# A change to a kernel

A Trainium2 kernel in raw Bass. Each change is traced through the code before it is run; then its result is given, and at the end why.

## The inputs

From the reference program:

~~~python
D_MODEL = 2048
BATCH = 1
SEQ = 256
DEPTH = 1
GRID_W = 64
N_META = 16
EPS = 1e-6
NEG_INF = -1e30
NA_HEADS = 8
NA_HEAD_DIM = 128
NA_WIN_ROWS = 8
NA_WIN_COLS = 16
NA_COL_BLOCK = 16
NA_KEY_COLS = NA_COL_BLOCK + NA_WIN_COLS
MLA_HEADS = 8
MLA_Q_RANK = 512
MLA_KV_RANK = 256
MLA_NOPE_DIM = 128
MLA_ROPE_DIM = 64
MLA_V_DIM = 128
MLA_QK_DIM = MLA_NOPE_DIM + MLA_ROPE_DIM
ROPE_THETA = 10000.0
Q_BLOCK = 128
D_FF = 5632
CONV_W = 3
NA_WIDTH = NA_HEADS * NA_HEAD_DIM
MLA_WIDTH = MLA_HEADS * MLA_V_DIM
D_MIX = NA_WIDTH + MLA_WIDTH
IN_COLS = 3 * NA_WIDTH + MLA_Q_RANK + MLA_KV_RANK + MLA_ROPE_DIM
IN_SPLITS = [NA_WIDTH, 2 * NA_WIDTH, 3 * NA_WIDTH, 3 * NA_WIDTH + MLA_Q_RANK, 3 * NA_WIDTH + MLA_Q_RANK + MLA_KV_RANK]
HEAD_DIM = 128
MOBA_HEADS = 8
MOBA_BLOCK = 256
MOBA_TOPK = 3
MOBA_Q_CHUNK = 32
SB_HEADS = 8
SB_Q_BLOCK = 128
POOL_WINDOWS = (2, 4, 8, 16)
POOL_GROUPS = len(POOL_WINDOWS)
POOL_GROUP = 256
POOL_WIDTH = POOL_GROUP * POOL_GROUPS
N_BRANCH = 3
def setup_inputs(seed=0):
    out = dict(first_inputs(seed))
    for name, value in second_inputs(seed + 1).items():
        if name != "x":
            out[name + "_2"] = value
    return out
def setup_inputs(seed=0):
    import zlib
    import numpy as np
    out = dict(_drawn_inputs(seed))
    spreads = {}
    factors = {'conv_b': 8.0,
     'norm_mix_2': 6.208,
     'norm_ffn_2': 17.829,
     'pool_scale_2': 8.0,
     'norm_final_2': 7.919,
     'rel_bias_2': 4.884}
    for name, (base, spread) in spreads.items():
        noise = np.random.default_rng([zlib.crc32(name.encode()), seed]).standard_normal(out[name].shape)
        drawn = base * np.exp(spread * noise) if base else spread * noise
        out[name] = __import__('jax').numpy.asarray(drawn.astype(out[name].dtype))
    for name, factor in factors.items():
        out[name] = (out[name] * factor).astype(out[name].dtype)
    return out
~~~

## The kernel

This version passes the check below. Parts that the changes do not touch are left out, as marked.

~~~python
from contextlib import ExitStack
import numpy as np
import concourse.bass as bass
from concourse import mybir
F32 = mybir.dt.float32
F32R = mybir.dt.float32r
ACT = mybir.ActivationFunctionType
ALU = mybir.AluOpType
AX_X = mybir.AxisListType.X
P = 128
D = 2048
DB = D // P
META = 16
SEQ = 256
L = META + SEQ
Q0 = META - 2
NQ = L - Q0
QT = 3
QR = NQ // QT
# ... lines 20 to 22 left out
HEADS = 8
EPS = 1e-6
NEG = -1e30
FF = 5632
FFB = FF // P
GRID = 64
ROWS = SEQ // GRID
RPR, RPW = 15, 2 * GRID - 1
ROPE = 64
# ... lines 32 to 34 left out
DISTS = 2 * SEQ - 1
COPIES = 32
BUCKETS = 32
# ... lines 38 to 45 left out
VEC_SIZES = dict(mix_g=DB, ffn_g=DB, conv_w=3 * FFB, conv_b=FFB, cq_g=CQB, ckv_g=CKVB, na_q_g=1,
                 na_k_g=1, q_nope_g=1, q_rope_g=1, k_nope_g=1, k_rope_g=1, out_g=DB, mix2_g=DB,
                 ffn2_g=DB, final_g=DB, pool_scale=HEADS)
VEC = {name: sum(list(VEC_SIZES.values())[:i]) for i, name in enumerate(VEC_SIZES)}
# ... lines 50 to 59 left out
def chunks_behind(at, j=0):
    return at.n + j if isinstance(at, At) else at.i * at.chunks + (at.first.n + j)
def groups_behind(at, per, j=0):
# ... lines 63 to 65 left out
        return at.past(chunks, groups)
    return Turn(at.first.past(chunks, groups), at.i, at.chunks, at.groups)
def slot_of(at, j):
    return (at.n + j if isinstance(at, At) else at.first.n + j) % RING
def loads_of_slot(at, j):
# ... lines 71 to 77 stand in the diff
    with ExitStack() as ctx:
        def sb(name, shape, dt=F32):
            return ctx.enter_context(nc.sbuf_tensor(name, shape, dt))
        def sem(name):
            return ctx.enter_context(nc.semaphore(name))
# ... lines 83 to 95 left out
        small = sb("small", [P, 4, 3])
# ... lines 97 to 103 left out
        def at(name, offset, shape, dt=F32):
            return nc.alloc_sbuf_tensor_at(name, shape, dt, offset=arena + offset)
# ... lines 106 to 123 left out
        vt = at("vt", T0 + 7616, [P, 3, P])
        sx = at("sx", T0 + 9152, [P, 3, L])
        pt = at("pt", T0 + 12416, [P, 3, NQ])
        sqr = at("sqr", T0 + 12416, [ROPE, L])
        qg = at("qg", T0 + 13504, [ROPE, L])
        osq = at("osq", T0 + 14592, [P, NQ])
        oq = at("oq", T0, [P, 4, NQ])
        mq = at("mq", T0, [P, 3, SEQ])
# ... lines 132 to 135 left out
        osq_na = at("osq_na", 38080, [P, NQ])
        spare = quads[:].rearrange("p a e n -> p (a e n)")
        sx_na = spare[:, 0:3 * L].rearrange("p (t n) -> p t n", t=3)
        pt_na = spare[:, 3 * L:3 * (L + NQ)].rearrange("p (t n) -> p t n", t=3)
        vt_na = spare[:, 3 * (L + NQ):3 * (L + NQ + P)].rearrange("p (t n) -> p t n", t=3)
        small_na = spare[:, 3 * (L + NQ + P):3 * (L + NQ + P) + 12].rearrange("p (k t) -> p k t", k=4)
        ss_na = rs_a
        dist = quad_a[0:HEADS].rearrange("p e n -> p (e n)")[:, 0:DISTS + 1]
        onehot_s = at("onehot_s", T0 + 2048, [BUCKETS, DISTS + 1])
# ... lines 145 to 151 stand in the diff
        qkvu = at("qkvu", 0, [P, 56, SEQ])
        yah = at("yah", 57344, [P, HEADS, SEQ], F32R)
        yal = at("yal", 65536, [P, HEADS, SEQ], F32R)
        ph = at("ph", 0, [P, HEADS, SEQ], F32R)
        pl = at("pl", 8192, [P, HEADS, SEQ], F32R)
# ... lines 157 to 166 left out
        invc = sb("invc", [P, 4, META])
# ... lines 168 to 174 left out
        acc = ctx.enter_context(nc.psum_tensor("acc", [P, 4, 512], F32))
        aux = ctx.enter_context(nc.psum_tensor("aux", [P, 4, 512], F32))
        cos_s, sin_s, kpe, kpe_sq = (tab[:, k, :] for k in range(4))
        kpe_g = quad_b[0:ROPE, 3, :]
        raw_landed = [sem(f"raw_landed{s}") for s in range(RING)]
        hi_ready, lo_ready = sem("hi_ready"), sem("lo_ready")
        chunk_used = sem("chunk_used")
        block_done = sem("block_done")
        bank_free = sem("bank_free")
        vec_landed, consts_landed, eps_ready = sem("vec_landed"), sem("consts_landed"), sem("eps_ready")
        h_landed = [sem(f"h_landed{q}") for q in range(4)]
        warm_ready = sem("warm_ready")
        xh_ready = sem("xh_ready")
        sq_ready, sq_used = sem("sq_ready"), sem("sq_used")
        x_ready = sem("x_ready")
        ss_ready, ss_sum, rs_ready = sem("ss_ready"), sem("ss_sum"), sem("rs_ready")
# ... lines 191 to 200 stand in the diff
        hg_ready, out_ready, stored = sem("hg_ready"), sem("out_ready"), sem("stored")
        STEPS = ("sqn", "sq", "sqa", "vc", "sums", "rs", "qk", "vtp", "vt", "scores", "sx", "exp", "p", "pt", "ptc", "ptd", "pv", "out", "done")
        S = {k: {s: sem(f"{k}_{s}") for s in STEPS} for k in ("na", "mla", "moba")}
        SB = {s: sem(f"sb_{s}") for s in ("copy", "z", "v", "zs", "ln", "sp", "cum", "u", "exp", "a", "pv", "out", "done")}
        class Att:
            def __init__(self, kind, rows, tiles, keys, key_rows, scale, sx, pt, vt, osq, small, ss):
                self.sx, self.pt, self.vt, self.osq, self.small, self.ss = sx, pt, vt, osq, small, ss
                self.kind, self.rows, self.tiles, self.keys, self.scale = kind, rows, tiles, keys, scale
# ... lines 209 to 214 stand in the diff
        AT_CQ = At()
        AT_CKV = AT_CQ.past(CD, 1)
        AT_QUP = AT_CKV.past(CD, 1)
        AT_KVUP = AT_QUP.past(6, 3)
        AT_QKV = AT_KVUP.past(4, 4)
# ... lines 220 to 234 left out
        NCONST = 3 * 16
        NA_DMAS = 7
# ... lines 237 to 241 left out
        def _(sp):
# ... lines 243 to 245 left out
            sp.dma_start(vec[:], vecs).then_inc(vec_landed, 16)
            def load_h(q):
                sp.dma_start(h[:, 4 * q:4 * q + 4, :], hT[:, 4 * q:4 * q + 4, :]).then_inc(h_landed[q], 16)
# ... lines 249 to 258 left out
            for dst, src in ((ones_s[:], ones), (ident_s[:], ident), (tab[:, 0:2, :], cos_sin)):
                sp.dma_start(dst, src).then_inc(consts_landed, 16)
# ... lines 261 to 264 left out
            for q in range(4):
                sp.wait_ge(out_ready, q + 1)
                sp.dma_start(out[:, 4 * q:4 * q + 4, :], h[:, 4 * q:4 * q + 4, META:L]).then_inc(stored, 16)
            sp.wait_ge(stored, 64)
        @block.gpsimd
        def _(pool):
            pool.dma_start(onehot_s[:], onehot).then_inc(dist_landed, 16)
            pool.dma_start(neg_s[:], neg).then_inc(dist_landed, 16)
            pool.dma_start(relT_s[:], relT).then_inc(dist_landed, 16)
            pool.dma_start(triu_s[:], triu).then_inc(tables_landed, 16)
            pool.dma_start(invc[:], inv_count).then_inc(tables_landed, 16)
            pool.wait_ge(dist_ready, 1)
# ... lines 277 to 285 stand in the diff
                    .then_inc(bias_landed, 16)
                for r in range(ROWS):
                    a = 0
                    while a < GRID:
                        q = r * GRID + a + 2
                        n = min(GRID - a, QR - q % QR)
                        src = bass.AP(rp.tensor, i * (RPR * GRID) + (a * HEADS * RPR + 7 - r) * GRID,
                                      [[HEADS * RPR * GRID, n], [GRID, ROWS], [1, GRID]])
# ... lines 294 to 301 stand in the diff
                pool.wait_ge(bias_free, i + (HEADS + 1))
                for t in range(2):
                    for p in range(0, P, COPIES):
                        pool.dma_start(bias2[p:p + COPIES, t, :],
                                       bass.AP(dist_dram.tensor, i * (DISTS + 1) + (SEQ - 1 - t * P - p),
                                               [[HEADS * (DISTS + 1) - 1, COPIES], [1, SEQ]])).then_inc(bias_landed, 16)
            pool.wait_ge(MOBA.s["done"], HEADS + 1)
            pool.dma_start(tril_s[:], tril).then_inc(tables_landed, 16)
            pool.wait_ge(bank_free, 4 + 4 * AT_MERGEA.g)
            pool.wait_ge(tables_landed, 48)
# ... lines 312 to 316 left out
            for g, w in enumerate(WINDOWS):
                u = qkvu[:, 6 * HEADS + 2 * g:6 * HEADS + 2 * g + 2, :]
                src, step = u, 1
                while step < w:
                    dst = pool_b[:] if step in (2, 8) else pool_a[:]
                    then(pool.tensor_copy(dst[:, :, 0:step], src[:, :, 0:step]))
                    then(pool.tensor_tensor(dst[:, :, step:SEQ], src[:, :, step:SEQ], src[:, :, 0:SEQ - step], ALU.add))
                    src, step = dst, 2 * step
                then(pool.tensor_tensor(src[:, :, 0:META], src[:, :, 0:META],
                                        invc[:, g, :].unsqueeze(1).to_broadcast([P, 2, META]), ALU.mult))
                then(pool.tensor_scalar(src[:, :, META:SEQ], src[:, :, META:SEQ], 1.0 / w, None, ALU.mult))
                then(pool.tensor_tensor(src, src, u, ALU.subtract))
                then(pool.tensor_copy(ph[:, 2 * g:2 * g + 2, :], src))
# ... lines 330 to 333 left out
        def _(act):
            def high_part(at, j):
# ... lines 336 to 339 left out
                act.activation(whi[:, slot_of(at, j), :], raw[:, slot_of(at, j), :], ACT.Copy).then_inc(hi_ready, 1)
            def high_parts(at, count, first=0):
                for j in range(first, count):
                    high_part(at, j)
            def inv_rms(dst, src, n_features, wait, wait_n, done):
                act.wait_ge(wait, wait_n)
                act.activation(dst, src, ACT.Ln, scale=1.0 / n_features, bias=eps_s[:, 0:1])
                act.drain()
                act.activation(dst, dst, ACT.Exp, scale=-0.5).then_inc(done, 1)
            def residual(at, b0, gain, cols, dst_cols, chunks, first=0, ahead=False):
                high_parts(at, chunks, first)
                if ahead:
                    high_part(shifted(at, chunks, 1), 0)
                for ob in range(4):
                    act.wait_ge(bank_free, groups_behind(at, 4, 4 + ob + 1))
                    if gain is not None:
                        act.activation(xh[:, bass.ds(b0 + ob, 1), dst_cols], h[:, bass.ds(b0 + ob, 1), cols],
                                       ACT.Copy, scale=vec[:, bass.ds(b0 + (VEC[gain] + ob), 1)])\
                            .then_inc(xh_ready, 1)
                n = cols.stop - cols.start
                act.activation(quad_b[:, :, 0:n], h[:, bass.ds(b0, 4), cols], ACT.Square).then_inc(sq_ready, 1)
            def exponentials(a, hd):
# ... lines 362 to 375 stand in the diff
            def outputs(a, hd, dst, gain):
                act.wait_ge(a.s["pv"], hd + 1)
                act.activation(flat(dst[:, bass.ds(hd, 1), 0:NQ]), aux[:, 3, 0:NQ], ACT.Copy,
                               scale=vec[:, bass.ds(hd + gain, 1)])
                act.activation(a.osq[:], aux[:, 3, 0:NQ], ACT.Square).then_inc(a.s["out"], 1)
            def mla_squares(hd):
                act.activation(sq2[:, 0, :], flat(qnope[:, bass.ds(hd, 1), :]), ACT.Square)
                act.activation(sq2[:, 1, :], flat(knope[:, bass.ds(hd, 1), :]), ACT.Square).then_inc(MLA.s["sqn"], 1)
                act.activation(vc[:], flat(vmla[:, bass.ds(hd, 1), :]), ACT.Copy)
            def mla_rope_squares(hd):
                act.activation(sqr[:], flat(qrope[:, bass.ds(hd, 1), :]), ACT.Square)
                act.activation(qg[:], flat(qrope[:, bass.ds(hd, 1), :]), ACT.Copy,
                               scale=vec[0:ROPE, VEC["q_rope_g"]:VEC["q_rope_g"] + 1]).then_inc(MLA.s["sq"], 1)
# ... lines 389 to 392 left out
            def na_values(hd):
                act.wait_ge(bank_free, 4 + 4 * (AT_QKV.g + 3 * (hd // 4) + 3))
                act.activation(vc_na[:], qkv[:, 2 * HEADS + hd, :], ACT.Copy).then_inc(NA.s["vc"], 1)
# ... lines 396 to 398 left out
            for q in range(4):
                act.wait_ge(h_landed[q], 16)
                for b in range(4 * q, 4 * q + 4):
                    act.activation(xh[:, b, :], h[:, b, :], ACT.Copy, scale=vec[:, VEC["mix_g"] + b:VEC["mix_g"] + b + 1])\
# ... lines 403 to 413 left out
            def latent(at, k0, blocks, gain, c0):
                act.wait_ge(bank_free, groups_behind(at, 4, 4 + 4))
                for k in range(blocks):
                    act.activation(lath[:, k0 + k, c0:L], quad_a[:, k, c0:L], ACT.Copy,
                                   scale=vec[:, gain + k:gain + k + 1])
                return act.activation(quad_b[:, 0:blocks, c0:L], quad_a[:, 0:blocks, c0:L], ACT.Square)
            high_parts(AT_CKV, 2)
            latent(AT_CQ, 0, CQB, VEC["cq_g"], Q0).then_inc(lat_hi, 1)
            high_parts(AT_CKV, 4, 2)
# ... lines 423 to 432 stand in the diff
                high_parts(AT_KVUP.past(g, g), 1)
            act.wait_ge(dist_ready, 1)
            act.wait_ge(bank_free, 4 + 4 * AT_QKV.g)
            mla_squares(0)
# ... lines 437 to 504 left out
            def ffn(start, turn0, k, before_silu):
                def turn(at, i, first):
# ... lines 507 to 512 left out
                    act.activation(acth[:, bass.ds(i * 4, 4), :], quad_a[:, :, 0:SEQ], ACT.Copy).then_inc(act_hi, 1)
# ... lines 514 to 526 left out
            with act.Fori(0, HEADS) as i:
                at = Turn(AT_IN2S, i, CD, 1)
                act.activation(mq[:], qkvu[:, 0:3 * HEADS, :].rearrange("p (s e) n -> p s e n", e=HEADS)
                               [:, :, bass.ds(i, 1), :].rearrange("p s e n -> p s (e n)"), ACT.Copy)\
                    .then_inc(MOBA.s["qk"], 1)
                for j in range(CD):
                    high_part(at, j)
                    if j == 0:
                        act.wait_ge(MOBA.s["scores"], i + 1)
                        act.activation(flat(vt[:, 0:2, :]), aux[:, 3, 0:2 * P], ACT.Copy).then_inc(MOBA.s["vt"], 1)
# ... lines 537 to 540 left out
                    elif j == 5:
                        act.wait_ge(MOBA.s["pv"], i + 1)
                        act.activation(flat(yah[:, bass.ds(i, 1), :]), aux[:, 3, 0:SEQ], ACT.Copy).then_inc(MOBA.s["out"], 1)
# ... lines 544 to 546 left out
            act.wait_ge(MOBA.s["done"], HEADS + 1)
            with act.Fori(0, 4) as i:
                at = Turn(AT_MERGEA, i, CD + CH, 2)
                for j in range(CD + CH):
# ... lines 551 to 556 left out
                    if step == 0:
                        act.wait_ge(SB["z"], hd + 1)
                        act.activation(flat(sbv[:]), aux[:, 1, 0:2 * P], ACT.Copy).then_inc(SB["v"], 1)
                        act.wait_ge(SB["zs"], hd + 1)
                        act.activation(sbl[:], sbz[:], ACT.Abs)
                        act.drain()
                        act.activation(sbl[:], sbl[:], ACT.Exp, scale=-1.0)
                        act.drain()
                        act.activation(sbl[:], sbl[:], ACT.Ln, bias=1.0).then_inc(SB["ln"], 1)
                    elif step == 3:
                        act.wait_ge(SB["u"], hd + 1)
                        act.activation(sbl[:], sbz[:], ACT.Exp).then_inc(SB["exp"], 1)
                    elif step == 5:
                        act.wait_ge(SB["pv"], hd + 1)
                        act.activation(flat(ych[:, bass.ds(hd, 1), :]), aux[:, 3, 0:SEQ], ACT.Copy).then_inc(SB["out"], 1)
# ... lines 572 to 587 left out
            for i in range(4):
# ... lines 589 to 595 left out
                act.activation(mh[:, 4 * i:4 * i + 4, :], msum[:, 4 * i:4 * i + 4, :], ACT.Copy).then_inc(m_hi, 1)
# ... lines 597 to 601 left out
            def times_final_g(b):
                act.activation(h[:, b, META:L], h[:, b, META:L], ACT.Copy,
                               scale=vec[:, VEC["final_g"] + b:VEC["final_g"] + b + 1]).then_inc(hg_ready, 1)
            for k in range(3):
                residual(AT_DOWN2.past(k * CF, k), 4 * k, None, slice(META, L), None, CF)
                act.drain()
# ... lines 608 to 612 left out
            for ob in range(4):
                act.wait_ge(bank_free, groups_behind(at, 4, 4 + ob + 1))
                act.activation(quad_b[:, ob, 0:SEQ], h[:, DB - 4 + ob, META:L], ACT.Square).then_inc(sq_ready, 1)
# ... lines 616 to 619 left out
        def _(dve):
# ... lines 621 to 625 left out
            def low_parts(at, count, first=0):
                for j in range(first, count):
                    low_part(at, j)
# ... lines 629 to 633 left out
            def times_rms(at, chunks, dst, cols, scale=None, rows=P):
                scale = rstd if scale is None else scale
# ... lines 636 to 640 left out
            def add_squares(n):
                for ob in range(4):
                    if ob:
                        dve.drain()
                    last = dve.tensor_tensor(ss[:, L - n:L], ss[:, L - n:L], quad_b[:, ob, 0:n], ALU.add)
                return last
            def residual(at, b0, chunks, gain, cols, dst_cols, xh0, sq0, scale=None, first=0, ahead=False):
                low_parts(at, chunks, first)
                n = cols.stop - cols.start
                for ob in range(4):
                    wait_block(at, chunks, ob)
                    src = acc[:, ob, 0:n]
                    if scale is not None:
                        dve.tensor_tensor(quad_a[:, ob, 0:n], src, scale[:, 0:n], ALU.mult)
                        dve.drain()
                        src = quad_a[:, ob, 0:n]
                    hb = flat(h[:, bass.ds(b0 + ob, 1), cols])
                    dve.tensor_tensor(hb, src, hb, ALU.add).then_inc(bank_free, 1)
# ... lines 659 to 662 left out
                for ob in range(4):
# ... lines 664 to 666 left out
                    dve.scalar_tensor_tensor(
                        flat(xl[:, bass.ds(b0 + ob, 1), dst_cols]), flat(h[:, bass.ds(b0 + ob, 1), cols]),
                        vec[:, bass.ds(b0 + (VEC[gain] + ob), 1)],
                        flat(xh[:, bass.ds(b0 + ob, 1), dst_cols]).bitcast(F32), ALU.mult, ALU.subtract)
                dve.wait_ge(sq_ready, sq0)
                add_squares(n).then_inc(x_ready, 1)
            def scaled_scores(a, hd, bias=None, bias_ready=None):
                R, T, K = a.rows, a.tiles, a.keys
                dve.wait_ge(a.s["scores"], hd + 1)
                if bias is None:
                    dve.tensor_reduce(a.small[0:R, 3, 0:T], aux[0:R, 0:T, 0:K], AX_X, ALU.max, negate=True)
                    dve.drain()
                    dve.tensor_scalar(a.small[0:R, 0, 0:T], a.small[0:R, 3, 0:T], a.scale, None, ALU.mult)\
# ... lines 680 to 697 stand in the diff
                dve.wait_ge(a.s["pt"], hd + 1)
                dve.tensor_copy(a.pt[0:KR2, 2, 0:a.nq], aux[0:KR2, 2, 0:a.nq]).then_inc(a.s["ptd"], 1)
            def outputs(a, hd, hi, lo, gain):
                dve.wait_ge(a.s["out"], hd + 1)
                dve.scalar_tensor_tensor(flat(lo[:, bass.ds(hd, 1), 0:NQ]), aux[:, 3, 0:NQ], vec[:, bass.ds(hd + gain, 1)],
                                         flat(hi[:, bass.ds(hd, 1), 0:NQ]).bitcast(F32), ALU.mult, ALU.subtract)
                dve.tensor_tensor(a.ss[:, Q0:L], a.ss[:, Q0:L], a.osq[:], ALU.add).then_inc(a.s["done"], 1)
            def rotated(dst, src):
                dve.drain()
                dve.tensor_tensor(dst[0:ROPE // 2], src[ROPE // 2:ROPE], sin_s[ROPE // 2:ROPE], ALU.mult)
                dve.tensor_tensor(dst[ROPE // 2:ROPE], src[0:ROPE // 2], sin_s[0:ROPE // 2], ALU.mult)
                dve.drain()
                dve.tensor_tensor(src, src, cos_s, ALU.mult)
                dve.drain()
                dve.tensor_tensor(dst, dst, src, ALU.add)
            def add_key_rope_squares(hd):
                dve.wait_ge(MLA.s["sqn"], hd + 1)
                dve.tensor_tensor(sq2[0:ROPE, 1, :], sq2[0:ROPE, 1, :], kpe_sq, ALU.add)
            def add_query_rope_squares(hd):
                dve.wait_ge(MLA.s["sq"], hd + 1)
                dve.tensor_tensor(sq2[0:ROPE, 0, :], sq2[0:ROPE, 0, :], sqr[:], ALU.add).then_inc(MLA.s["sqa"], 1)
            def mla_normed(hd):
                dve.wait_ge(MLA.s["rs"], hd + 1)
                dve.scalar_tensor_tensor(qn[:, 0:NQ], flat(qnope[:, bass.ds(hd, 1), Q0:L]),
                                         vec[:, VEC["q_nope_g"]:VEC["q_nope_g"] + 1], sq2[:, 0, Q0:L],
                                         ALU.mult, ALU.mult)
# ... lines 724 to 727 left out
                dve.drain()
                dve.tensor_tensor(qr[:, 0:NQ], sqr[:, Q0:L], sq2[0:ROPE, 0, Q0:L], ALU.mult)\
                    .then_inc(MLA.s["qk"], 1)
            def na_normed(hd):
                dve.wait_ge(NA.s["rs"], hd + 1)
                dve.scalar_tensor_tensor(qn_na[:, 0:NQ], qkv[:, hd, Q0:L],
                                         vec[:, VEC["na_q_g"]:VEC["na_q_g"] + 1], sq2_na[:, 0, Q0:L], ALU.mult, ALU.mult)
                dve.scalar_tensor_tensor(kn_na[:], qkv[:, HEADS + hd, :],
                                         vec[:, VEC["na_k_g"]:VEC["na_k_g"] + 1], sq2_na[:, 1, :], ALU.mult, ALU.mult)\
                    .then_inc(NA.s["qk"], 1)
# ... lines 738 to 742 left out
            dve.drain()
# ... lines 744 to 748 left out
            for q in range(4):
                for b in range(4 * q, 4 * q + 4):
                    dve.wait_ge(xh_ready, b + 1)
                    last = dve.scalar_tensor_tensor(xl[:, b, :], h[:, b, :],
                                                    vec[:, VEC["mix_g"] + b:VEC["mix_g"] + b + 1],
                                                    xh[:, b, :].bitcast(F32), ALU.mult, ALU.subtract)
# ... lines 755 to 766 left out
            times_rms(AT_CQ, CD, lambda ob: quad_a[:, ob, Q0:L], slice(Q0, L))
            dve.memset(ss[:], 0.0)
            low_parts(AT_CKV, 2)
            dve.wait_ge(lat_hi, 1)
            for k in range(CQB):
                last = dve.scalar_tensor_tensor(latl[:, k, Q0:L], quad_a[:, k, Q0:L],
                                                vec[:, VEC["cq_g"] + k:VEC["cq_g"] + k + 1],
                                                lath[:, k, Q0:L].bitcast(F32), ALU.mult, ALU.subtract)
            last.then_inc(lat_ready, 1)
            low_parts(AT_CKV, CD, 2)
            for k in range(CKVB):
                wait_block(AT_CKV, CD, k)
# ... lines 779 to 784 stand in the diff
                                                vec[:, VEC["ckv_g"] + k:VEC["ckv_g"] + k + 1],
                                                lath[:, CQB + k, :].bitcast(F32), ALU.mult, ALU.subtract)
# ... lines 787 to 795 stand in the diff
                for ob in range(4):
                    wait_block(at, 2, ob)
# ... lines 798 to 805 stand in the diff
                if g == 0:
                    dve.wait_ge(lat_rs, 2)
                times_rms(at, 1, lambda ob: (knope if g < 2 else vmla)[:, 4 * (g % 2) + ob, :], slice(0, L), rs_b)
            dve.wait_ge(dist_sum, 1)
            dve.tensor_tensor(dist, aux[0:HEADS, 0, 0:DISTS + 1], neg_s[:], ALU.add).then_inc(dist_ready, 1)
            dve.memset(ss_na[:], 0.0)
            for j in range(6 * CD):
                hd, step = j // 6, j % 6
                na = hd - 4
                def evict_group():
                    if j % CD == CD - 1:
                        half, part = divmod(j // CD, 3)
                        c0 = 0 if part else Q0
                        times_rms(AT_QKV.past(j - CD + 1, j // CD), CD,
                                  lambda ob: qkv[:, part * HEADS + 4 * half + ob, c0:L], slice(c0, L))
                if step == 0:
                    add_key_rope_squares(hd)
# ... lines 823 to 833 stand in the diff
                elif step == 2:
# ... lines 835 to 841 stand in the diff
                        probabilities(NA, na)
                    scaled_scores(MLA, hd)
                    low_part(AT_QKV, j)
                    evict_group()
# ... lines 846 to 849 left out
                    low_part(AT_QKV, j)
                else:
                    copy_transposed(MLA, hd)
                    if na >= 0:
# ... lines 854 to 870 stand in the diff
                copy_transposed(NA, hd)
                low_part(at, 3)
                if hd == 4:
                    dve.wait_ge(rs_ready, 2)
                    dve.memset(ss[:], 0.0)
# ... lines 876 to 885 stand in the diff
            dve.wait_ge(rs_ready, 3)
            residual(AT_OUTA, 0, CH, "ffn_g", slice(Q0, L), slice(Q0, L), lambda b: DB + b, 5, rs_a, 2, True)
            with dve.Fori(1, 4) as i:
                residual(Turn(AT_OUTA, i, CH, 1), i * 4, CH, "ffn_g", slice(Q0, L), slice(Q0, L),
                         lambda b: i * 4 + (DB + b), i + 5, rs_a, 1, True)
            dve.memset(quad_a[:, :, NQ:NQ + 1], 0.0)
            def ffn(start, turn0, k, conv):
                c0 = Q0 if conv else META
                nt = L - c0
                def turn(at, i, done=0):
                    low_parts(at, CD, done)
                    dve.wait_ge(rs_ready, k)
                    times_rms(at, CD, lambda ob: (quad_a if conv else quad_b)[:, ob, 0:nt], slice(c0, L))
                    dve.drain()
                    if conv:
                        for tap in range(3):
                            low_part(shifted(at, CD, 1), tap)
                            if tap:
                                dve.drain()
                            for ob in range(4):
                                w = vec[:, bass.ds(i * 4 + (VEC["conv_w"] + tap * FFB + ob), 1)]
                                src = quad_a[:, ob, 1 + tap:1 + tap + SEQ]
                                if tap == 0:
                                    last = dve.tensor_scalar(quad_b[:, ob, 0:SEQ], src, w,
                                                             vec[:, bass.ds(i * 4 + (VEC["conv_b"] + ob), 1)],
                                                             ALU.mult, ALU.add)
                                else:
                                    last = dve.scalar_tensor_tensor(quad_b[:, ob, 0:SEQ], src, w, quad_b[:, ob, 0:SEQ],
# ... lines 914 to 922 left out
                    dve.drain()
# ... lines 924 to 947 left out
            with dve.Fori(0, HEADS) as i:
                at = Turn(AT_IN2S, i, CD, 1)
                for j in range(CD):
# ... lines 951 to 955 left out
                    elif j == 5:
                        dve.wait_ge(MOBA.s["out"], i + 1)
                        dve.tensor_tensor(flat(yal[:, bass.ds(i, 1), :]), aux[:, 3, 0:SEQ],
                                          flat(yah[:, bass.ds(i, 1), :]).bitcast(F32), ALU.subtract)\
                            .then_inc(MOBA.s["done"], 1)
# ... lines 961 to 963 left out
            def branch(at, i, gate_n, dst):
                dve.wait_ge(gate_out, gate_n)
                for ob in range(4):
                    wait_block(at, CH, ob)
                    dve.tensor_tensor(dst(ob), acc[:, ob, 0:SEQ], quad_a[:, ob, 0:SEQ], ALU.mult).then_inc(bank_free, 1)
            dve.wait_ge(tables_landed, 48)
            with dve.Fori(0, 4) as i:
                start = Turn(AT_MERGEA, i, CD + CH, 2)
                for j in range(CD + CH):
# ... lines 973 to 978 left out
                    if step == 0:
                        dve.wait_ge(SB["z"], hd + 1)
                        dve.tensor_scalar(sbz[:], aux[:, 0, 0:SBN], float(P) ** -0.5, None, ALU.mult).then_inc(SB["zs"], 1)
                    elif step == 1:
                        dve.wait_ge(SB["ln"], hd + 1)
                        dve.scalar_tensor_tensor(sbs[:], sbz[:], 0.0, sbl[:], ALU.max, ALU.add)
                        dve.drain()
# ... lines 986 to 989 left out
                        dve.drain()
# ... lines 991 to 1011 left out
            with dve.Fori(0, 4) as i:
                for b in range(2):
# ... lines 1014 to 1019 left out
                    dve.drain()
# ... lines 1021 to 1034 left out
            for q in range(4):
                dve.wait_ge(hg_ready, 4 * q + 4)
                hq = h[:, 4 * q:4 * q + 4, META:L]
# ... lines 1038 to 1040 left out
        def _(pe):
            def chunk(at, j, chunks, x_hi, x_lo, n, blocks=4, width=P, row=GC, per_chunk=2, halfway=None):
                slot = slot_of(at, j)
                pe.wait_ge(lo_ready, chunks_behind(at, j + 1))
                for ob in range(blocks):
# ... lines 1046 to 1051 left out
                    for t in range(per_chunk):
                        c = t * row + ob * width
                        hi, lo = whi[:, slot, c:c + w], wlo[:, slot, c:c + w]
                        kt = j * per_chunk + t
                        pe.matmul(dst, hi, x_hi(kt), start=kt == 0, stop=False)
                        pe.matmul(dst, hi, x_lo(kt), start=False, stop=False)
                        last = pe.matmul(dst, lo, x_hi(kt), start=False, stop=kt == chunks * per_chunk - 1)
# ... lines 1059 to 1072 left out
                        pe.wait_ge(x_ready, x0 + j // 2 + 1)
                    chunk(at, j, CD, x_hi, x_lo, n)
                    if j == CD - 3:
                        token_sums(x_ready, x0 + 4)
            def transpose_probabilities(a, hd):
# ... lines 1078 to 1083 stand in the diff
            def weigh_values(a, hd):
                pe.wait_ge(a.s["ptc"], hd + 1)
# ... lines 1086 to 1092 stand in the diff
                for kt, k, nk in tiles:
                    last = pe.transpose(aux[0:nk, 3, kt * P:kt * P + P], src[:, k:k + nk], ident_s[:])
                return last
            def x1(t):
                return lambda kt: t[:, kt, :]
            def x2(t):
                return lambda kt: t[:, kt, 0:SEQ]
            def xq(t):
                return lambda kt: t[:, kt, 0:NQ]
            def xtail(t):
                return lambda kt: t[:, kt, Q0:L]
# ... lines 1104 to 1120 left out
            for j in range(CD):
# ... lines 1122 to 1126 left out
                if j == CD - 2:
                    pe.wait_ge(consts_landed, NCONST)
# ... lines 1129 to 1151 left out
            def mla_sums(hd):
# ... lines 1153 to 1156 left out
                transpose_values(vc, MLA.kt).then_inc(MLA.s["sums"], 1)
# ... lines 1158 to 1174 left out
            def na_values(hd):
                pe.wait_ge(NA.s["vc"], hd + 1)
                pe.wait_ge(NA.s["done"], hd + 1)
                transpose_values(vc_na, NA.kt).then_inc(NA.s["vtp"], 1)
            for j in range(6 * CD):
# ... lines 1180 to 1189 left out
                elif step == 1 and na >= 0:
                    pe.wait_ge(MLA.s["rs"], hd + 1)
                    na_scores(na)
                    pe.wait_ge(MLA.s["vt"], hd + 1)
                    na_values(na)
                elif step == 2:
                    if na >= 0:
                        pe.wait_ge(NA.s["sx"], na + 1)
# ... lines 1198 to 1228 left out
            for j in range(CH):
# ... lines 1230 to 1232 left out
                chunk(AT_OUTA, j, CH, xq(mixah), xq(mixal), NQ)
            with pe.Fori(1, 4) as i:
                group(Turn(AT_OUTA, i, CH, 1), CH, xq(mixah), xq(mixal), NQ)
            def ffn(start, c0, c1, n, x0):
                def turn(at, first):
                    xs = (lambda kt: xh[:, kt, c0:c0 + n], lambda kt: xl[:, kt, c0:c0 + n], n)
                    norm_in_first_group(at, *xs, x0) if first else group(at, CD, *xs)
                    group(shifted(at, CD, 1), CD, lambda kt: xh[:, kt, c1:c1 + SEQ], lambda kt: xl[:, kt, c1:c1 + SEQ],
# ... lines 1241 to 1248 left out
            ffn(AT_FFN, Q0, META, NQ, 8)
# ... lines 1250 to 1253 left out
            with pe.Fori(0, HEADS) as i:
                at = Turn(AT_IN2S, i, CD, 1)
                for j in range(CD):
                    chunk(at, j, CD, x2(xh), x2(xl), SEQ)
# ... lines 1258 to 1265 stand in the diff
                    elif j == 5:
                        weigh_values(MOBA, i)
            pe.wait_ge(tables_landed, 48)
            pe.wait_ge(MOBA.s["done"], HEADS + 1)
# ... lines 1270 to 1333 left out
def _chunks(w, c0, c1, rows=2, width=GC):
# ... lines 1335 to 1339 left out
def _layout(inputs):
# ... lines 1341 to 1385 left out
    stream.append(np.zeros((RING, P, CE), np.float32))
    wts = np.concatenate(stream)
    def column(a, n=P):
        c = np.zeros((P, 1), np.float32)
        c[:n, 0] = a
        return c
    cols = dict(
# ... lines 1393 to 1398 left out
        out_g=np.concatenate([_blocks(f["na_out_g"], HEADS), _blocks(f["mla_out_g"], HEADS)], axis=1),
# ... lines 1400 to 1402 left out
    vecs = np.concatenate([cols[k] for k in VEC_SIZES], axis=1)
    tokens = np.concatenate([f["meta_tokens"], f["x"][0]], axis=0)
    hT = tokens.T.reshape(DB, P, L).transpose(1, 0, 2)
    rpb = f["na_rpb"][0]
# ... lines 1407 to 1413 stand in the diff
    i = np.arange(P)
    half = ROPE // 2
# ... lines 1416 to 1427 stand in the diff
    bucket = np.where(dist < 16, np.maximum(dist, 0), np.minimum(large, BUCKETS - 1))
    onehot = np.zeros((BUCKETS, DISTS + 1), f4)
    causal = dist >= 0
    onehot[bucket[causal], np.arange(DISTS)[causal]] = 1
    neg = np.zeros((HEADS, DISTS + 1), f4)
    neg[:, :DISTS][:, ~causal] = NEG
# ... lines 1434 to 1442 stand in the diff
    from concourse.bass_utils import run_bass_kernel_spmd
    nc = bacc.Bacc("TRN2", target_bir_lowering=False, num_devices=1)
    given = _layout(inputs)
    arrays, args = {}, []
    for name in _ARGS:
        a = np.ascontiguousarray(given[name])
        arrays[f"in_{name}"] = a
        args.append(nc.dram_tensor(f"in_{name}", a.shape, F32, kind="ExternalInput").ap())
    out = nc.dram_tensor("out_T", (P, DB, SEQ), F32, kind="ExternalOutput").ap()
    build(nc, *args, out)
    r = run_bass_kernel_spmd(nc, [arrays], core_ids=[0])
    got = np.asarray(r.results[0]["out_T"])
    return np.ascontiguousarray(got.transpose(2, 1, 0).reshape(1, SEQ, D))
~~~

## The check

Each version is built for the chip and then run in the instruction-level simulator with its race detector on. The run must end, and the outputs must be finite and agree with the reference within bounds. A version can fail by a data race, a semaphore race, a deadlock, NaN or inf, wrong values, a read of memory that it has not written, or a refusal by the build. The simulator fills memory that was never written with NaN and refuses most reads of bytes that still belong to an earlier tile.

## Change 1, to the kernel above

~~~diff
--- before.py
+++ after.py
@@ -71,7 +71,7 @@
     if isinstance(at, At):
         return (at.n + j) // RING + 1
     return at.i * (at.chunks // RING) + ((at.first.n + j) // RING + 1)
-def build(nc, hT, wts, vecs, ident, ones, tril, triu, cos_sin, rp, meta_b, na_mask, relT, onehot,
+def build(nc, hT, wts, vecs, ident, ones, tril, triu, cos_sin, rp, meta_b, relT, onehot,
           neg, inv_count, out):
     NCH = wts.shape[0]
     dist_dram = nc.dram_tensor("distances", (COPIES, HEADS, DISTS + 1), F32, kind="Internal").ap()
@@ -145,7 +145,6 @@
         neg_s = at("neg_s", T0 + 4096, [HEADS, DISTS + 1])
         relT_s = at("relT_s", T0 + 6144, [BUCKETS, HEADS])
         bias = at("bias", 26112, [P, 3, L])
-        mask_s = at("mask_s", 29376, [P, 3, L])
         bias2 = at("bias2", T0 + 4352, [P, 2, SEQ])
         acth = at("acth", 0, [P, FFB, SEQ], F32R)
         actl = at("actl", FFB * SEQ * 4, [P, FFB, SEQ], F32R)
@@ -191,10 +190,10 @@
         lat_hi, lat_ready, lat_sum, lat_rs = sem("lat_hi"), sem("lat_ready"), sem("lat_sum"), sem("lat_rs")
         silu_in, silu_out = sem("silu_in"), sem("silu_out")
         act_hi, act_ready = sem("act_hi"), sem("act_ready")
-        bias_landed, bias_masked, bias_free = sem("bias_landed"), sem("bias_masked"), sem("bias_free")
+        bias_landed, bias_free = sem("bias_landed"), sem("bias_free")
         dist_landed, dist_sum, dist_ready, dist_stored = (
             sem("dist_landed"), sem("dist_sum"), sem("dist_ready"), sem("dist_stored"))
-        mask_landed, tables_landed = sem("mask_landed"), sem("tables_landed")
+        tables_landed = sem("tables_landed")
         pool_step, pool_ready = sem("pool_step"), sem("pool_ready")
         yb_hi, gate_out = sem("yb_hi"), sem("gate_out")
         m_sum, m_hi, m_ready = sem("m_sum"), sem("m_hi"), sem("m_ready")
@@ -209,6 +208,12 @@
                 self.nq = rows * tiles
                 self.kt = [(k // key_rows, k, min(key_rows, keys - k)) for k in range(0, keys, key_rows)]
                 self.s = S[kind]
+                self.spans = [(t + 1) * rows if kind == "moba" else keys for t in range(tiles)]
+            def whole(self):
+                return len(set(self.spans)) == 1
+            def parts(self):
+                return [(slice(0, self.tiles), self.keys)] if self.whole() else \
+                    [(slice(t, t + 1), n) for t, n in enumerate(self.spans)]
         NA = Att("na", QR, QT, L, KR, float(P) ** -0.5, sx_na, pt_na, vt_na, osq_na, small_na, ss_na)
         MLA = Att("mla", QR, QT, L, KR, float(MLA_QK) ** -0.5, sx, pt, vt, osq, small, ss)
         MOBA = Att("moba", P, SEQ // P, SEQ, P, float(P) ** -0.5, sx, pt, vt, osq, small, ss)
@@ -277,9 +282,9 @@
             pool.dma_start(dist_dram.rearrange("c h d -> h c d"), dist.unsqueeze(1).to_broadcast([HEADS, COPIES, DISTS + 1]))\
                 .then_inc(dist_stored, 16)
             pool.wait_ge(chunk_used, AT_QKV.n)
-            pool.dma_start(mask_s[0:QR], na_mask).then_inc(mask_landed, 16)
-            pool.memset(bias[:], 0.0).then_inc(bias_free, 1)
-            pool.wait_ge(mask_landed, 16)
+            pool.memset(bias[:], 0.0)
+            pool.drain()
+            pool.memset(bias[0:2, 0, META:L], NEG).then_inc(bias_free, 1)
             with pool.Fori(0, HEADS) as i:
                 pool.wait_ge(bias_free, i + 1)
                 pool.dma_start(bias[0:QR, :, 0:META], bass.AP(meta_b.tensor, i * META, [[0, QR], [0, 3], [1, META]]))\
@@ -294,8 +299,6 @@
                         dst = bias[q % QR:q % QR + n, q // QR, META:L].rearrange("p (r c) -> p r c", c=GRID)
                         pool.dma_start(dst, src).then_inc(bias_landed, 16)
                         a += n
-                pool.wait_ge(bias_landed, i * (16 * NA_DMAS) + 16 * NA_DMAS)
-                pool.tensor_tensor(bias[0:QR], bias[0:QR], mask_s[0:QR], ALU.add).then_inc(bias_masked, 1)
             pool.wait_ge(dist_stored, 16)
             pool.wait_ge(chunk_used, AT_IN2.n + 1)
             with pool.Fori(0, HEADS) as i:
@@ -362,14 +365,20 @@
                 act.wait_ge(a.s["sx"], hd + 1)
                 src, scale = (aux, a.scale) if a is MLA else (a.sx, 1.0)
                 for t in range(a.tiles):
-                    last = act.activation(a.sx[0:a.rows, t, 0:a.keys], src[0:a.rows, t, 0:a.keys], ACT.Exp,
+                    n = a.spans[t]
+                    last = act.activation(a.sx[0:a.rows, t, 0:n], src[0:a.rows, t, 0:n], ACT.Exp,
                                           bias=a.small[0:a.rows, 0, t:t + 1], scale=scale,
                                           accum_out=a.small[0:a.rows, 1, t:t + 1])
                 last.then_inc(a.s["exp"], 1)
             def copy_transposed(a, hd):
                 act.wait_ge(a.s["pt"], hd + 1)
                 r = a.kt[0][2]
-                act.activation(a.pt[0:r, 0:2, 0:a.nq], aux[0:r, 0:2, 0:a.nq], ACT.Copy).then_inc(a.s["ptc"], 1)
+                if a.whole():
+                    act.activation(a.pt[0:r, 0:2, 0:a.nq], aux[0:r, 0:2, 0:a.nq], ACT.Copy).then_inc(a.s["ptc"], 1)
+                    return
+                for kt, k, nk in a.kt:
+                    last = act.activation(a.pt[0:nk, kt, k:a.nq], aux[0:nk, kt, k:a.nq], ACT.Copy)
+                last.then_inc(a.s["ptc"], 1)
             def copy_values_transposed(a):
                 act.activation(flat(a.vt[0:KR, 0:2, :]), aux[0:KR, 3, 0:2 * P], ACT.Copy)
                 act.activation(a.vt[0:KR2, 2, :], aux[0:KR2, 3, 2 * P:3 * P], ACT.Copy).then_inc(a.s["vt"], 1)
@@ -423,10 +432,11 @@
             inv_rms(rs_a[:, Q0:L], aux[:, 3, Q0:L], CQB * P, lat_sum, 1, lat_rs)
             for j in range(4, CD):
                 high_part(AT_CKV, j)
+            high_parts(AT_QUP, 2)
             latent(AT_CKV, CQB, CKVB, VEC["ckv_g"], 0)
             act.activation(kpe_g, kpe, ACT.Copy, scale=vec[0:ROPE, VEC["k_rope_g"]:VEC["k_rope_g"] + 1])
             act.activation(kpe_sq, kpe, ACT.Square).then_inc(lat_hi, 1)
-            for g in range(3):
+            for g in range(1, 3):
                 high_parts(AT_QUP.past(2 * g, g), 2)
             inv_rms(rs_b[:], aux[:, 3, 0:L], CKVB * P, lat_sum, 2, lat_rs)
             for g in range(4):
@@ -680,18 +690,21 @@
                         .then_inc(a.s["sx"], 1)
                     return
                 dve.wait_ge(*bias_ready)
-                dve.scalar_tensor_tensor(a.sx[0:R, 0:T, 0:K], aux[0:R, 0:T, 0:K], a.scale, bias[0:R, 0:T, 0:K],
-                                         ALU.mult, ALU.add).then_inc(bias_free, 1)
+                for t, n in a.parts():
+                    last = dve.scalar_tensor_tensor(a.sx[0:R, t, 0:n], aux[0:R, t, 0:n], a.scale, bias[0:R, t, 0:n],
+                                                    ALU.mult, ALU.add)
+                last.then_inc(bias_free, 1)
                 dve.drain()
-                dve.tensor_reduce(a.small[0:R, 0, 0:T], a.sx[0:R, 0:T, 0:K], AX_X, ALU.max, negate=True)\
-                    .then_inc(a.s["sx"], 1)
+                for t, n in a.parts():
+                    last = dve.tensor_reduce(a.small[0:R, 0, t], a.sx[0:R, t, 0:n], AX_X, ALU.max, negate=True)
+                last.then_inc(a.s["sx"], 1)
             def probabilities(a, hd):
                 R, T, K = a.rows, a.tiles, a.keys
                 dve.wait_ge(a.s["exp"], hd + 1)
                 dve.reciprocal(a.small[0:R, 2, 0:T], a.small[0:R, 1, 0:T])
                 dve.drain()
-                for t in range(T):
-                    last = dve.tensor_scalar(a.sx[0:R, t, 0:K], a.sx[0:R, t, 0:K], a.small[0:R, 2, t:t + 1], None,
+                for t, n in enumerate(a.spans):
+                    last = dve.tensor_scalar(a.sx[0:R, t, 0:n], a.sx[0:R, t, 0:n], a.small[0:R, 2, t:t + 1], None,
                                              ALU.mult)
                 last.then_inc(a.s["p"], 1)
             def copy_transposed(a, hd):
@@ -779,6 +792,7 @@
                 dve.tensor_tensor(quad_a[:, k, :], acc[:, k, 0:L], rstd[:], ALU.mult).then_inc(bank_free, 1)
             wait_block(AT_CKV, CD, 3)
             dve.tensor_tensor(kpe, acc[0:ROPE, 2, 0:L], rstd[0:ROPE, :], ALU.mult).then_inc(bank_free, 2)
+            low_parts(AT_QUP, 2)
             dve.wait_ge(lat_hi, 2)
             for k in range(CKVB):
                 last = dve.scalar_tensor_tensor(latl[:, CQB + k, :], quad_a[:, k, :],
@@ -787,9 +801,13 @@
             last.then_inc(lat_ready, 1)
             for g in range(3):
                 at = AT_QUP.past(2 * g, g)
-                low_parts(at, 2)
                 if g == 0:
                     dve.wait_ge(lat_rs, 1)
+                else:
+                    low_parts(at, 2)
+                if g == 1:
+                    dve.wait_ge(consts_landed, NCONST)
+                    rotated(kpe, kpe_g)
                 if g < 2:
                     times_rms(at, 2, lambda ob: qnope[:, 4 * g + ob, Q0:L], slice(Q0, L), rs_a)
                     continue
@@ -798,8 +816,6 @@
                     dve.tensor_tensor(qrope[:, 2 * ob, Q0:L], acc[0:ROPE, ob, 0:NQ], rs_a[0:ROPE, Q0:L], ALU.mult)
                     dve.tensor_tensor(qrope[:, 2 * ob + 1, Q0:L], acc[ROPE:P, ob, 0:NQ], rs_a[ROPE:P, Q0:L], ALU.mult)\
                         .then_inc(bank_free, 1)
-            dve.wait_ge(consts_landed, NCONST)
-            rotated(kpe, kpe_g)
             for g in range(4):
                 at = AT_KVUP.past(g, g)
                 low_parts(at, 1)
@@ -823,11 +839,14 @@
                     if hd:
                         outputs(MLA, hd - 1, mixbh, mixbl, VEC["out_g"] + HEADS)
                     add_query_rope_squares(hd)
+                    if na >= 0:
+                        rotated(sqr[:], qg[:])
                     low_part(AT_QKV, j)
                     if na >= 0:
                         na_normed(na)
                 elif step == 1:
-                    rotated(sqr[:], qg[:])
+                    if na < 0:
+                        rotated(sqr[:], qg[:])
                     low_part(AT_QKV, j)
                     evict_group()
                     mla_normed(hd)
@@ -835,7 +854,7 @@
                     if na == 0:
                         dve.wait_ge(dist_stored, 16)
                     if na >= 0:
-                        scaled_scores(NA, na, bias, (bias_masked, na + 1))
+                        scaled_scores(NA, na, bias, (bias_landed, (na + 1) * 16 * NA_DMAS))
                     low_part(AT_QKV, j)
                 elif step == 3:
                     if na >= 0:
@@ -854,17 +873,22 @@
                         outputs(NA, na, mixah, mixal, VEC["out_g"])
                     low_part(AT_QKV, j)
                     evict_group()
+            def add_to_h(hd):
+                dve.drain()
+                hq = h[:, 4 * (hd - 4):4 * (hd - 3), Q0:L]
+                dve.tensor_tensor(hq, hq, oq[:], ALU.add)
             for hd in range(4, HEADS):
                 at = AT_OUTB.past((hd - 4) * CH, hd - 4)
                 if hd == 4:
                     outputs(MLA, HEADS - 1, mixbh, mixbl, VEC["out_g"] + HEADS)
                     dve.drain()
                     dve.sem_inc(ss_ready, 1)
-                else:
+                na_normed(hd)
+                if hd > 4:
                     outputs(NA, hd - 1, mixah, mixal, VEC["out_g"])
-                na_normed(hd)
+                    add_to_h(hd - 1)
                 low_part(at, 0)
-                scaled_scores(NA, hd, bias, (bias_masked, hd + 1))
+                scaled_scores(NA, hd, bias, (bias_landed, (hd + 1) * 16 * NA_DMAS))
                 low_part(at, 1)
                 probabilities(NA, hd)
                 low_part(at, 2)
@@ -876,10 +900,8 @@
                 for ob in range(4):
                     wait_block(at, CH, ob)
                     dve.tensor_tensor(oq[:, ob, :], acc[:, ob, 0:NQ], rs_b[:, 0:NQ], ALU.mult).then_inc(bank_free, 1)
-                dve.drain()
-                hq = h[:, 4 * (hd - 4):4 * (hd - 3), Q0:L]
-                dve.tensor_tensor(hq, hq, oq[:], ALU.add)
             outputs(NA, HEADS - 1, mixah, mixal, VEC["out_g"])
+            add_to_h(HEADS - 1)
             dve.drain()
             dve.sem_inc(ss_ready, 1)
             low_parts(AT_OUTA, 2)
@@ -1078,6 +1100,8 @@
                 pe.wait_ge(a.s["p"], hd + 1)
                 for t in range(a.tiles):
                     for kt, k, nk in a.kt:
+                        if k >= a.spans[t]:
+                            continue
                         last = pe.transpose(aux[0:nk, kt, t * a.rows:(t + 1) * a.rows], a.sx[0:a.rows, t, k:k + nk],
                                             ident_s[0:a.rows, 0:a.rows])
                 last.then_inc(a.s["pt"], 1)
@@ -1086,7 +1110,8 @@
                 if len(a.kt) > 2:
                     pe.wait_ge(a.s["ptd"], hd + 1)
                 for kt, k, nk in a.kt:
-                    last = pe.matmul(aux[:, 3, 0:a.nq], a.vt[0:nk, kt, :], a.pt[0:nk, kt, 0:a.nq], start=kt == 0,
+                    q = 0 if a.whole() else k
+                    last = pe.matmul(aux[:, 3, q:a.nq], a.vt[0:nk, kt, :], a.pt[0:nk, kt, q:a.nq], start=kt == 0,
                                      stop=kt == len(a.kt) - 1)
                 last.then_inc(a.s["pv"], 1)
             def transpose_values(src, tiles):
@@ -1258,8 +1283,8 @@
                     if j == 0:
                         pe.wait_ge(MOBA.s["qk"], i + 1)
                         pe.wait_ge(MOBA.s["done"], i + 1)
-                        for t in range(2):
-                            pe.matmul(aux[:, t, 0:SEQ], mq[:, 0, t * P:(t + 1) * P], mq[:, 1, :], start=True, stop=True)
+                        for t, n in enumerate(MOBA.spans):
+                            pe.matmul(aux[:, t, 0:n], mq[:, 0, t * P:(t + 1) * P], mq[:, 1, 0:n], start=True, stop=True)
                         transpose_values(mq[:, 2, :], MOBA.kt).then_inc(MOBA.s["scores"], 1)
                     elif j == 3:
                         transpose_probabilities(MOBA, i)
@@ -1407,7 +1432,10 @@
     rows = np.zeros((HEADS, RPR, RPW), rpb.dtype)
     lo = GRID - 1 - (rpb.shape[2] // 2)
     rows[:, :, lo:lo + rpb.shape[2]] = rpb
-    rp = np.stack([rows[:, :, GRID - 1 - c:2 * GRID - 1 - c] for c in range(GRID)])
+    c = np.arange(GRID)
+    start = np.clip(c - 8, 0, GRID - 16)[:, None]
+    seen = (c[None] >= start) & (c[None] < start + 16)
+    rp = np.stack([np.where(seen[k], rows[:, :, GRID - 1 - k:2 * GRID - 1 - k], np.float32(NEG)) for k in range(GRID)])
     return dict(hT=hT, wts=wts, vecs=vecs, rp=rp, meta_b=f["na_meta_bias"][0], relT=f["rel_bias_2"].T, **_constants())
 def _constants():
     f4 = np.float32
@@ -1416,12 +1444,6 @@
     sign = np.where(np.arange(ROPE) < half, 1, -1)[:, None]
     inv = (f4(10000.0) ** (-np.arange(0, ROPE, 2, dtype=f4) / f4(ROPE))).astype(f4)
     ang = np.concatenate([inv, inv])[:, None] * np.arange(L, dtype=f4)[None, :]
-    c = np.arange(GRID)
-    start = np.clip(c - 8, 0, GRID - 16)
-    seen = (c[None] >= start[:, None]) & (c[None] < start[:, None] + 16)
-    mask = np.zeros((NQ, L), f4)
-    mask[2:, META:] = np.where(np.tile(seen, (ROWS, ROWS)), 0.0, NEG)
-    mask[:2, META:] = NEG
     dist = SEQ - 1 - np.arange(DISTS)
     nf = np.maximum(dist, 1).astype(f4)
     large = 16 + (np.log(nf / f4(16)) / f4(np.log(2048 / 16)) * f4(16)).astype(np.int32)
@@ -1434,9 +1456,9 @@
     count = np.minimum(np.arange(META)[None] + 1, np.array(WINDOWS)[:, None]).astype(f4)
     return dict(ident=np.eye(P, dtype=f4), ones=np.ones((P, P), f4), tril=(i[:, None] > i[None]).astype(f4),
                 triu=(i[:, None] < i[None]).astype(f4), cos_sin=np.stack([np.cos(ang), np.sin(ang) * sign], axis=1).astype(f4),
-                na_mask=mask.reshape(QT, QR, L).transpose(1, 0, 2), onehot=onehot, neg=neg,
+                onehot=onehot, neg=neg,
                 inv_count=np.broadcast_to(f4(1) / count, (P, len(WINDOWS), META)))
-_ARGS = ("hT", "wts", "vecs", "ident", "ones", "tril", "triu", "cos_sin", "rp", "meta_b", "na_mask", "relT",
+_ARGS = ("hT", "wts", "vecs", "ident", "ones", "tril", "triu", "cos_sin", "rp", "meta_b", "relT",
          "onehot", "neg", "inv_count")
 def kernel(**inputs):
     import concourse.bacc as bacc
~~~

### Trace

1. The hunks in order.
- `build` and `_ARGS` lose `na_mask`; `mask_s`, `bias_masked` and `mask_landed` go.
- `Att` gains `spans`, `whole`, `parts`.
- Pool: `bias` is zeroed, drained, and `bias[0:2, 0, META:L]` set to NEG; the mask add goes.
- ACT: `exponentials` and `copy_transposed` use spans; `high_parts(AT_QUP, 2)` moves ahead of `latent(AT_CKV...)`.
- DVE: `scaled_scores` and `probabilities` use spans; `low_parts(AT_QUP, 2)` moves up; `rotated(kpe, kpe_g)` moves into g == 1; `rotated(sqr, qg)` moves to step 0 for na >= 0; NA waits on `bias_landed`.
- DVE tail: `na_normed(hd)` precedes `outputs(NA, hd - 1)`; the add of `oq` into `h` is deferred.
- PE: transposes, value matmuls and MOBA scores are narrowed.
- Host: NEG is folded into `rp`.

2. Arguments. The new `_ARGS` order is hT, wts, vecs, ident, ones, tril, triu, cos_sin, rp, meta_b, relT, onehot, neg, inv_count, then `out`. The signature matches it. This closes.

3. Host mask. `rows[:, :, GRID-1-k:2*GRID-1-k]` has shape [8,15,64] and `seen[k]` [64], so it broadcasts on the key column. The old mask used the same `seen` for every row pair. Old value: rpb + NEG; new value: NEG. Both vanish after Exp, since each row keeps visible keys.

4. Are the meta query rows still masked? L=272, Q0=14, NQ=258, QR=86. Token rows start at q=2, so partitions 0 and 1 of tile 0 are never targets of the `rp` DMAs. They keep NEG in META:L, and the meta DMA writes only 0:META. The old mask did exactly this.

5. Do two Pool memsets over the same bytes race? `pool.drain()` lies between them, and the increment of `bias_free` rides on the second. The first DMA waits `bias_free` >= 1, so both fills precede it.

6. Does `bias_landed` count right? The DMAs per head are 1 for meta; r=0: 64; r=1: 20+44; r=2: 42+22; r=3: 64. That is 1+1+2+2+1 = 7 = NA_DMAS, or 112 per head. Head 0 waits 112, head 3 448, head 7 896. Could head na+1's DMAs fill head na's count? They wait `bias_free` >= na+2, which the DVE increments only after reading head na. No mixture is possible, and the Trainium skill's DMA page says the full count means the data landed. After head 7, `bias_free` is 9, which is what `i + (HEADS + 1)` needs at i=0. The removed Pool wait is thus covered by the DVE's own wait.

7. Spans. NA and MLA give [272,272,272], so `parts()` is one slice(0,3) with 272: the old instructions. MOBA gives [128,256]. Scores write bank 0 columns 0:128 and bank 1 columns 0:256. DVE reads `aux[0:R, t, 0:n]`, exactly those. The dropped half of tile 0 is future keys; `neg` holds NEG for dist < 0, so their probabilities were zero. `small[0:R, 0, t]` with a slice keeps a column for each tile.

8. Does any MOBA read touch stale bytes? Exp and the scaling cover 0:n. Transposes: t=0 gives kt=0 only; t=1 gives kt=0 and 1. They write bank 0 columns 0:256 and bank 1 columns 128:256. ACT copies `aux[0:nk, kt, k:a.nq]`: 0:256 and 128:256. PE reads `pt` in the same ranges. Nothing unwritten is read.

9. Accumulation in bank 3. kt=0 with start writes columns 0:256; kt=1 without start writes 128:256. The Trainium skill's PSUM page says a matmul without the first flag adds where the bit is set; the first set all 256 columns. The matmul with `stop` writes only columns 128:256, but that page says last_mm has no observable effect on hardware. The sums stand.

10. Could the moved QUP parts deadlock? Chunk order stays CKV 0..7, QUP 0,1, then g=1,2 on both engines. ACT's new parts precede its wait on bank_free; DVE's follow the CKV evictions and precede its `lat_hi` wait. Freeing a ring slot needs PE to use CKV chunks, whose high parts and low parts are already issued. The inner waits of `high_part` are left out, but the printed order forms no cycle.

11. kpe rotation. `dve.wait_ge(lat_hi, 2)` precedes it, and ACT attaches that increment after writing `kpe_g` and `kpe_sq`. `kpe_g` is quad_b block 3; `latent` squares fill blocks 0:2. g=1 writes `qnope`, so there is no overlap. Constants: PE already waits `NCONST` in the first group, so the new place cannot block.

12. `rotated(sqr, qg)` at step 0. `sqr` and `qg` alias `pt`. ACT itself writes them before `MLA.s["sq"]`, which `add_query_rope_squares` waits on. The `sqr` read by that add is followed by the drain opening `rotated`. NA work between writes other buffers, and `mla_normed` at step 1 drains before reading `sqr`.

13. Does the deferred `oq` get overwritten? `oq` is T0..T0+4128. NA buffers run beside MLA's T0 buffers in the main loop, so they stay outside. `add_to_h(hd-1)` precedes iteration hd's new writes to `oq` in the in-order DVE queue, with drains between. For hd=4 nothing is pending; hd=5 adds blocks 0:4; the final call adds 12:16 before `residual(AT_OUTA...)`. `add_to_h` drains before reading.

14. `na_normed(hd)` before `outputs(NA, hd-1)`: is `qn_na` free? DVE already passed `scores` of hd-1, so PE finished reading it. Can `NA.s["rs"]` for hd need `done` of hd-1, giving a cycle? The PE and ACT tail lines are left out. The printed `na_values` waits `NA.s["done"]` separately, after scores, which points to `done` guarding bank 3 for values. No printed line makes the cycle.

15. Weighing. No certain fault is found. The riskiest new access is DVE's read of `bias` without the Pool stage; the exact 112-per-head wait and the `bias_free` gate close it. The residual doubt is the unseen chain behind `rs` in the tail, where a deadlock would show. The forecast is a pass.

Verdict before the run: it passes the check (chance of passing: 80 in 100).

### Result

The version passed the check. It also gave the right result on a Trainium2 chip.

## Why change 1 passed

A near version failed with a data race:

~~~text
RaceCondition: Single-core race (core 0)
READ(oq_72) without proper synchronization with prior op WRITE(oq_72) which is DVE instruction #401, but this READ is only synchronized with DVE instructions through #398.
Prior Instruction I-3872 : DVE TensorTensor wait:S[block_done]>=46 out=[dt.float32@oq_72_set:[[1032, 128], [1, 258]]] in=[dt.float32@acc_set:[[2048, 128], [1, 258]], dt.float32@rs_b_set:[[272, 128], [1, 258]]] op=AluOpType.mult  update:S[bank_free]++1
Current Instruction I-3885 : DVE TensorTensor out=[dt.float32@h_set+14:[[4352, 128], [272, 4], [1, 258]]] in=[dt.float32@h_set+14:[[4352, 128], [272, 4], [1, 258]], dt.float32@oq_72_set:[[1032, 128], [1, 1032]]] op=AluOpType.add 
~~~

From that version to this one:

~~~diff
--- before.py
+++ after.py
@@ -875,4 +875,5 @@
                     evict_group()
             def add_to_h(hd):
+                dve.drain()
                 hq = h[:, 4 * (hd - 4):4 * (hd - 3), Q0:L]
                 dve.tensor_tensor(hq, hq, oq[:], ALU.add)
~~~

The easiest place to break was the deferred add. `tensor_tensor(oq[:, ob, :], acc[:, ob, 0:NQ], rs_b[:, 0:NQ], ALU.mult)` writes `oq` at the end of one head. `dve.tensor_tensor(hq, hq, oq[:], ALU.add)` now reads it in the next iteration, after `na_normed(hd)` and `outputs(NA, hd - 1, ...)`. Those lines contain waits on other engines but no printed drain. The `dve.drain()` that opens `add_to_h` orders the read after the writes.

The near version lacks only that line. Its message names the pair: I-3872 writes the first 258 columns of `oq` from the first bank of `acc`, which is `ob` = 0. I-3885 adds all 1032 columns into `h` from block 0, so it is `add_to_h(4)`. It was synchronized only through DVE instruction #398, and the write is #401. The message gives the checker's rule: program order on DVE alone is not synchronization.

The Trainium skill's VectorE page likewise calls a same-engine read-after-write unsafe, but says one intervening DVE op removed the measured staleness. Four printed DVE ops intervene here, so harm from the near version on a chip is unclear; not run.

The mask removal holds through seven DMAs, 112 counts, per head, gated by `bias_free`.

The trace in hindsight. The forecast was right. Step 13 decided it with "`add_to_h` drains before reading", the very line the near version lacks. Step 15 ranked the `bias` read as riskiest instead, and step 6 had closed that with a correct count: 1+1+2+2+1 = 7 DMAs, 112 per head, 896 at head 7.

Step 14 rested on left-out PE and ACT tail lines, and step 10 on the unseen waits in `high_part`; the pass settles both doubts about a deadlock in the simulator. Step 13's placing of the NA buffers outside `oq` also rested partly on unprinted offsets. The separate chip run gave the right result.

To carry over. When a DVE read is moved away from the write it depends on, check that a drain or a wait covering that write still stands between the write and the read; intervening DVE instructions did not satisfy the race detector here.
